# A change to a kernel

A Trainium2 kernel in Tile for eight cores. Each change is traced through the code before it is run; then its result is given, and at the end why.

## The inputs

From the reference program:

~~~python
D_MODEL = 1024
BATCH = 1
SEQ = 2048
DEPTH = 1
CHUNK = 64
N_META = 16
META_PAD = CHUNK - N_META
GDN_HEADS = 8
GDN_DK = 128
GDN_DV = 128
GDN_CONV = 4
GDN_QK_W = GDN_HEADS * GDN_DK
GDN_V_W = GDN_HEADS * GDN_DV
SWA_HEADS = 16
SWA_KV_HEADS = 4
SWA_GROUPS = SWA_HEADS // SWA_KV_HEADS
SWA_HD = 64
SWA_Q_W = SWA_HEADS * SWA_HD
SWA_KV_W = SWA_KV_HEADS * SWA_HD
WINDOW = 128
WINDOW_CHUNKS = WINDOW // CHUNK
N_BRANCH = 2
IN_WIDTHS = (GDN_QK_W, GDN_QK_W, GDN_V_W, GDN_V_W, GDN_HEADS, GDN_HEADS,
             SWA_Q_W, SWA_KV_W, SWA_KV_W, SWA_Q_W, D_MODEL, D_MODEL)
IN_VALUE_SEGMENTS = (2, 8)
DEEPNORM_ALPHA = (2.0 * DEPTH) ** 0.25
DEEPNORM_BETA = (8.0 * DEPTH) ** -0.25
LN_EPS = 1e-5
RMS_EPS = 1e-6
L2_EPS = 1e-6
kernel_name = "hybrid_gdn_swa_sink_alibi_metatoken_deepnorm"
~~~

The reference program's inputs, by name, type and shape, before any split over the cores:

~~~text
x: bfloat16 [1, 2048, 1024]
meta_tokens: bfloat16 [16, 1024]
w_in: bfloat16 [1, 1024, 8720]
b_gate: bfloat16 [1, 2048]
conv_w: bfloat16 [1, 4, 3072]
a_log: bfloat16 [1, 8]
dt_bias: bfloat16 [1, 8]
gdn_norm_w: bfloat16 [1, 128]
sinks: bfloat16 [1, 16]
w_proj_a: bfloat16 [1, 1024, 1024]
w_proj_b: bfloat16 [1, 1024, 1024]
w_out: bfloat16 [1, 1024, 1024]
ln_w: bfloat16 [1, 1024]
ln_b: bfloat16 [1, 1024]
~~~

## The kernel

This version passes the check below. Parts that the changes do not touch are left out, as marked.

~~~python
import collections
import numpy as np
import ml_dtypes
import concourse.bass as bass
import concourse.tile as tile
from concourse import mybir
from concourse.kernels.custom_comms.mesh import tile_mesh_allgather_device, tile_mesh_alltoall_device
F32 = mybir.dt.float32
BF16 = mybir.dt.bfloat16
ACTF = mybir.ActivationFunctionType
ALU = mybir.AluOpType
AX = mybir.AxisListType
BF = ml_dtypes.bfloat16
GROUPS = [list(range(8))]
LP = 2176
UNITS = 17
NEG = -1.0e30
ALPHA = 2.0 ** 0.25
QSCALE_LN = -0.5 * float(np.log(128.0))
LEVELS = (1, 2, 4, 8, 16, 32, 64)
HALF = ((0, 9), (9, 8))
def input_shard_spec():
    return {}
def _tables():
# ... lines 25 to 37 left out
    for n, (_, nu) in enumerate(HALF):
# ... lines 39 to 53 left out
    t["metab"] = meta
    return t
def kernel(tc, ins, outs):
    nc = tc.nc
    T = {k: nc.inline_tensor(v, name="tb_" + k) for k, v in _tables().items()}
    x = ins["x"]
    w_in = ins["w_in"][0, :, :].rearrange("(ko p) n -> p ko n", p=128)
    V, S, G, PE = nc.vector, nc.scalar, nc.gpsimd, nc.tensor
    pid = nc.sync.partition_id()
    pida = nc.scalar.partition_id()
    pidv = nc.vector.partition_id()
    pidg = nc.gpsimd.partition_id()
    with (
        tc.sbuf_pool(name="const", bufs=1) as cp,
        tc.sbuf_pool(name="main", bufs=1) as mp,
        tc.sbuf_pool(name="wts", bufs=2) as wp,
        tc.sbuf_pool(name="rot", bufs=2) as rp,
        tc.psum_pool(name="psA", bufs=2) as psA,
        tc.psum_pool(name="psB", bufs=4) as psB,
        tc.psum_pool(name="psC", bufs=2) as psC,
    ):
        def bank(dtype=F32, n=512):
            return psB.tile([128, n], dtype, tag="g", name="gbank")
        def cload(name, shape, src, dt=F32, eng=None):
            tl = cp.tile(shape, dt, tag=name, name=name)
            (eng or nc.gpsimd).dma_start(tl[:], src)
            return tl
        ident = cload("ident", [128, 128], T["ident"][:, :], BF16, nc.sync)
        wo_ = mp.tile([128, 8, 976], BF16, name="wown", tag="wown")
        WQ, WK, WV, WZ, WQB, WKK, WZB, WVB = 0, 128, 256, 384, 512, 640, 768, 896
        w4 = w_in[:, :, 0:4096].rearrange("p ko (k n) -> p ko k n", k=4)
        def own(dst, src, n):
            nc.scalar.dma_start(wo_[:, :, dst:dst + n], w_in[:, :, src])
        xr = []
        for b2 in range(8):
            t_ = mp.tile([128, 2, 1024], BF16, tag="big", name="xr", bufs=8)
            nc.sync.dma_start(t_[:], x[0, 256 * b2:256 * b2 + 256, :].rearrange("(t p) n -> p t n", p=128))
            xr.append(t_)
        metx = mp.tile([16, 1024], BF16, name="metx", tag="pT", bufs=2)
        nc.scalar.dma_start(metx[:], ins["meta_tokens"][:, :])
        own(WK, bass.ds(1024 + pida * 128, 128), 128)
        own(WVB + 64, bass.ds(4096, 16), 16)
        own(WVB, bass.ds(5392 + (pida // 2) * 64, 64), 64)
        own(WQ, bass.ds(pida * 128, 128), 128)
        own(WV, bass.ds(2048 + pida * 128, 128), 128)
        own(WKK, bass.ds(5136 + (pida // 2) * 64, 64), 64)
        own(WQB, bass.ds(4112 + pida * 128, 128), 128)
        own(WZ, bass.ds(3072 + pida * 128, 128), 128)
        own(WZB, bass.ds(5648 + pida * 128, 128), 128)
        pk = cp.tile([128, 128], BF16, name="pk")
        V.memset(pk[:], 0.0)
        for kind, off in ((0, 1024), (1, 0), (2, 2048)):
            nc.gpsimd.dma_start(pk[4 * kind:4 * kind + 4, :], ins["conv_w"][0, :, bass.ds(off + pidg * 128, 128)])
        nc.gpsimd.dma_start(pk[16:32, :], ins["b_gate"][0, :].rearrange("(t p) -> t p", p=128))
        nc.gpsimd.dma_start(pk[32:33, :], ins["gdn_norm_w"][:, :])
        alogb = cload("alogb", [128, 1], ins["a_log"][0:1, bass.ds(pidg, 1)].to_broadcast([128, 1]), BF16)
        dtb = cload("dtb", [128, 1], ins["dt_bias"][0:1, bass.ds(pidg, 1)].to_broadcast([128, 1]), BF16)
        tri = cload("tri", [128, 2, 128], T["tri"][:, :, :], F32)
        sel = [cload("sel%d" % n, [6 * nu, 2 * nu], T["sel%d" % n][:, :], BF16) for n, (_, nu) in enumerate(HALF)]
        cmask = cload("cmask", [128, 128], T["cmask"][:, :], BF16)
        lmask = cload("lmask", [128, 7, 128], T["lmask"][:, :, :], BF16)
        sinkb = cp.tile([128, 1], BF16, name="sinkb")
        for two in range(2):
            nc.gpsimd.dma_start(sinkb[64 * two:64 * two + 64], ins["sinks"][0:1, bass.ds(pidg * 2 + two, 1)].to_broadcast([64, 1]))
        ones1 = cp.tile([128, 1], BF16, name="ones1")
        V.memset(ones1[:], 1.0)
        onesm = cp.tile([128, 128], BF16, name="onesm")
        V.memset(onesm[:], 1.0 / 128.0)
        eps6 = cp.tile([128, 1], F32, name="eps6")
        V.memset(eps6[:], 1e-6)
        eps5 = cp.tile([128, 1], F32, name="eps5")
        V.memset(eps5[:], 1e-5)
        xT = mp.tile([128, 8, LP], BF16, name="xT", tag="xT")
        G.memset(xT[:, :, 0:112], 0.0)
        kqf = mp.tile([128, 2, LP], BF16, name="kq", tag="kq")
        G.memset(kqf[:, :, 0:112], 0.0)
        vTf = mp.tile([128, LP], BF16, name="vT", tag="vT")
        G.memset(vTf[:, 0:112], 0.0)
        kb = mp.tile([128, LP], BF16, name="kb")
        G.memset(kb[:, 0:112], 0.0)
        qb = mp.tile([128, 2048], BF16, name="qb")
        zs = mp.tile([128, 2048], BF16, name="zs")
        yb = mp.tile([128, 8, 2, 128], BF16, name="yb")
        vN = mp.tile([128, UNITS, 64], BF16, name="vN")
        bav = cp.tile([128, UNITS, 16], F32, name="bav")
        ssq = cp.tile([128, 2, UNITS], F32, name="ssq")
        def xtrans(b):
            pt = psC.tile([128, 8, 128], BF16, tag="t", name="xtp")
            if b < 0:
                for ko in range(8):
                    PE.transpose(pt[:, ko, :16], metx[:16, ko * 128:(ko + 1) * 128], ident[:16, :16])
                V.tensor_copy(xT[:, :, 112:128], pt[:, :, :16])
                return
            for ko in range(8):
                PE.transpose(pt[:, ko], xr[b // 2][:, b % 2, ko * 128:(ko + 1) * 128], ident[:])
            (V.tensor_copy if b % 2 == 0 else S.copy)(xT[:, :, 128 + 128 * b:256 + 128 * b], pt[:])
        def vba(u0, n):
            pt = psC.tile([128, 6, 80], F32, tag="t", name="vbp")
            for k in range(n):
                for ko in range(8):
                    PE.matmul(pt[:, k], xT[:, ko, 128 * (u0 + k):128 * (u0 + k) + 128], wo_[:, ko, WVB:WVB + 80], start=ko == 0, stop=ko == 7)
            S.copy(vN[:, u0:u0 + n], pt[:, :n, 0:64])
            V.tensor_copy(bav[:, u0:u0 + n], pt[:, :n, 64:80])
        def proj512(woff, g):
            pm = psA.tile([128, 512], F32, tag="mm", name="pm")
            for ko in range(8):
                PE.matmul(pm[:], wo_[:, ko, woff:woff + 128], xT[:, ko, 128 + 512 * g:640 + 512 * g], start=ko == 0, stop=ko == 7)
            return pm
        raws = {}
        def proj_kqv(g, kind):
            n = 528 if g == 0 else 512
            base = 112 if g == 0 else 128 + 512 * g
            raw = mp.tile([128, 532], BF16, tag=("T1", "U1", "U2")[kind], name="raw", bufs=2)
            if g == 0:
                pp = psC.tile([128, 16], F32, tag="t", name="prep")
                for ko in range(8):
                    PE.matmul(pp[:], wo_[:, ko, (WK, WQ, WV)[kind]:(WK, WQ, WV)[kind] + 128], xT[:, ko, 112:128], start=ko == 0, stop=ko == 7)
                V.memset(raw[:, 0:3], 0.0)
                S.copy(raw[:, 3:19], pp[:])
            else:
                prev = raws[kind]
                V.tensor_copy(raw[:, 0:3], prev[0][:, prev[1]:prev[1] + 3])
            raws[kind] = (raw, n)
            pm = proj512((WK, WQ, WV)[kind], g)
            S.copy(raw[:, 3 + n - 512:3 + n], pm[:])
            acc = mp.tile([128, 528], F32, tag="acc", name="acc", bufs=2)
            V.tensor_scalar(acc[:, :n], raw[:, 0:n], pkT[:, 4 * kind:4 * kind + 1], None, ALU.mult)
            for jj in range(1, 4):
                V.scalar_tensor_tensor(acc[:, :n], raw[:, jj:jj + n], pkT[:, 4 * kind + jj:4 * kind + jj + 1], acc[:, :n], ALU.mult, ALU.add)
            dst = vTf[:, base:base + n] if kind == 2 else kqf[:, kind, base:base + n]
            S.activation(dst, acc[:, :n], ACTF.Silu)
        def norms(g):
            u0, n = (0, 5) if g == 0 else (1 + 4 * g, 4)
            ps = psC.tile([128, 2, 5], F32, tag="t", name="pss")
            for kind in range(2):
                sq = mp.tile([128, 640], BF16, tag="pp", name="sq", bufs=2)
                kv_ = kqf[:, kind, 128 * u0:128 * (u0 + n)]
                G.tensor_tensor(sq[:, :128 * n], kv_, kv_, ALU.mult)
                for k in range(n):
                    PE.matmul(ps[:, kind, k:k + 1], sq[:, 128 * k:128 * k + 128], ones1[:], start=True, stop=True)
            V.tensor_copy(ssq[:, :, u0:u0 + n], ps[:, :, :n])
        fill = collections.deque()
        def run(gen, rate=1.0):
            due = 0.0
            for _ in gen:
                due += rate
                while due >= 1.0:
                    due -= 1.0
                    if fill:
                        fill.popleft()()
        def merge(a, b):
            done = [False, False]
            while not all(done):
                for n, g_ in enumerate((a, b)):
                    if not done[n]:
                        try:
                            next(g_)
                            yield
                        except StopIteration:
                            done[n] = True
        def drain(keep=0):
            while len(fill) > keep:
                fill.popleft()()
        G.tensor_copy(wo_[:, :, WKK + 64:WKK + 128], wo_[:, :, WKK:WKK + 64])
        for b in range(16):
            xtrans(b)
            if b == 0:
                pkp = psC.tile([128, 128], BF16, tag="t", name="pkp")
                PE.transpose(pkp[:], pk[:], ident[:])
                pkT = cp.tile([128, 128], F32, name="pkT")
                V.tensor_copy(pkT[:], pkp[:])
                bgh = cp.tile([128, 16], F32, name="bgh")
                V.tensor_scalar(bgh[:], pkT[:, 16:32], 0.5, None, ALU.mult)
                xtrans(-1)
            if b % 4 == 3:
                g = b // 4
                proj_kqv(g, 0)
                vba(*((0, 5) if g == 0 else (1 + 4 * g, 4)))
                if g > 0:
                    norms(g - 1)
                proj_kqv(g, 1)
                proj_kqv(g, 2)
        ea = cp.tile([128, 1], F32, name="ea")
        S.activation(ea[:], alogb[:], ACTF.Exp)
        dtf = cp.tile([128, 1], F32, name="dtf")
        V.tensor_copy(dtf[:], dtb[:])
        y = cp.tile([128, 2, UNITS], F32, name="y_sp")
        V.tensor_scalar(y[:, 0], bav[:, :, bass.ds(pidv, 1)].rearrange("p u o -> p (u o)"), -1.0, None, ALU.mult)
        V.tensor_scalar(y[:, 1], bav[:, :, bass.ds(pidv + 8, 1)].rearrange("p u o -> p (u o)"), dtf[:], None, ALU.add)
        ya = cp.tile([128, 2, UNITS], F32, name="ya_sp")
        V.scalar_tensor_tensor(ya[:], y[:], -1.0, y[:], ALU.mult, ALU.max)
        S.activation(ya[:], ya[:], ACTF.Exp, scale=-1.0)
        S.activation(ya[:], ya[:], ACTF.Ln, bias=1.0)
        V.scalar_tensor_tensor(ya[:], y[:], 0.0, ya[:], ALU.max, ALU.add)
        gb = cp.tile([128, 2, UNITS], F32, name="gb")
        V.tensor_scalar(gb[:, 0], ya[:, 0], -1.0, None, ALU.mult)
        V.tensor_scalar(gb[:, 1], ya[:, 1], ea[:], -1.0, ALU.mult, ALU.mult)
        ps_gc = psC.tile([128, 2, UNITS], F32, tag="t", name="ps_gc")
        PE.matmul(ps_gc[:, 0], tri[:, 0], gb[:, 1], start=True, stop=True)
        PE.matmul(ps_gc[:, 1], tri[:, 1], gb[:, 1], start=True, stop=True)
        gc = cp.tile([128, 2, UNITS], F32, name="gc")
        V.tensor_copy(gc[:], ps_gc[:])
        S32 = cp.tile([128, 128], F32, name="S32")
        hs = [dict(), dict()]
        def factors(hf):
            u0, nu = HALF[hf]
            us = slice(u0, u0 + nu)
            lnn = cp.tile([128, 2, nu], F32, name=f"lnn{hf}")
            S.activation(lnn[:], ssq[:, :, us], ACTF.Ln, bias=eps6[:])
            V.tensor_scalar(lnn[:, 0], lnn[:, 0], -0.5, None, ALU.mult)
            V.tensor_scalar(lnn[:, 1], lnn[:, 1], -0.5, QSCALE_LN, ALU.mult, ALU.add)
            col = cp.tile([128, nu], F32, name=f"col{hf}")
            V.tensor_tensor(col[:], lnn[:, 0], gc[:, 0, us], ALU.subtract)
            rw = cp.tile([128, nu, 2], F32, name=f"rw{hf}")
            fl = cp.tile([128, 4, nu], F32, name=f"fl{hf}")
            V.tensor_tensor(fl[:, 0], lnn[:, 0], gc[:, 0, us], ALU.add)
            V.tensor_tensor(fl[:, 0], fl[:, 0], gb[:, 0, us], ALU.add)
            V.tensor_copy(rw[:, :, 0], fl[:, 0])
            V.tensor_tensor(rw[:, :, 1], lnn[:, 1], gc[:, 0, us], ALU.add)
            V.tensor_copy(fl[:, 1], gb[:, 0, us])
            V.tensor_tensor(fl[:, 2], col[:], gc[:, 1, us], ALU.add)
            V.tensor_copy(fl[:, 3], gc[:, 1, us])
            fac = cp.tile([128, 4, nu], F32, name=f"fac{hf}")
            S.activation(fac[:], fl[:], ACTF.Exp)
            w = 2 * nu
            w3 = cp.tile([128, 3, w], BF16, name=f"w3{hf}")
            rwf = rw[:].rearrange("p u b -> p (u b)")
            res = cp.tile([128, w], F32, name=f"res{hf}")
            V.tensor_copy(w3[:, 0], rwf)
            V.tensor_tensor(res[:], rwf, w3[:, 0], ALU.subtract)
            V.tensor_copy(w3[:, 1], res[:])
            V.tensor_tensor(w3[:, 2], res[:], w3[:, 1], ALU.subtract)
            ps_r = psC.tile([128, 128], BF16, tag="t", name="ps_r")
            PE.transpose(ps_r[:3 * w], w3[:].rearrange("p a b -> p (a b)"), ident[:])
            rT = cp.tile([3 * w, 128], BF16, name=f"rT{hf}")
            V.tensor_copy(rT[:], ps_r[:3 * w])
            hs[hf].update(col=col, fac=fac, rT=rT, w=w)
        def gram(hf):
# ... lines 292 to 295 left out
            ba = mp.tile([128, 9, 2, 128], BF16, name="ba", tag="big", bufs=8)
            R = mp.tile([128, 9, 256], BF16, name="R", tag="big", bufs=8)
            qk_ = mp.tile([128, 2, 9, 128], BF16, name="qk_", tag="big", bufs=8)
# ... lines 299 to 301 left out
            for b0 in starts:
# ... lines 303 to 312 left out
                ee = rp.tile([128, 2, 256], BF16, tag="ee", name="ee", bufs=2)
# ... lines 314 to 317 left out
            for b0 in range(nu % 2, nu, 4):
# ... lines 319 to 321 left out
                eq = rp.tile([128, 512], BF16, tag="ee", name="eq", bufs=2)
# ... lines 323 to 325 left out
            for b0, n in (((0, 5), (5, 4)) if nu == 9 else ((0, 4), (4, 4))):
                pk_ = psC.tile([128, 8, 128], BF16, tag="t", name="pk_")
                pv_ = psC.tile([128, 8, 128], BF16, tag="t", name="pv_")
# ... lines 329 to 332 left out
                def sc(m):
                    return d["fac"][:, m, b0:b0 + n].unsqueeze(2).to_broadcast([128, n, 128])
# ... lines 335 to 338 left out
        def inverse(hf):
# ... lines 340 to 346 left out
            def new(nm, st, bufs=2):
                tag = f"{nm}{st['i'] if nu == 9 else st['i'] + 1}"
                return mp.tile([128, st["n"], 128], BF16, tag="acc" if tag == "T2" else tag, name=nm, bufs=bufs)
            def mk(st, lv):
                n = st["n"]
                M = new("M", st, 1)
                G.tensor_tensor(M[:], ba[:, st["b"]:st["b"] + n, 0], lmask[:, lv].unsqueeze(1).to_broadcast([128, n, 128]), ALU.mult)
                return M
            def v3(ap, n):
                return ap[:, :n * 128].rearrange("p (a b) -> p a b", b=128)
            for st in grp:
                n = st["n"]
                M = mk(st, 0)
                U = new("U", st, 2)
                G.tensor_tensor(U[:], M[:], ident[:].unsqueeze(1).to_broadcast([128, n, 128]), ALU.add)
                pt = psC.tile([128, 8, 128], BF16, tag="t", name="ptT")
                for k in range(n):
                    PE.transpose(pt[:, k], U[:, k], ident[:])
                Tm = new("T", st, 2)
                S.copy(Tm[:], pt[:, :n])
                st.update(U=U, T=Tm)
                yield
            for lv in range(1, 7):
                for st in grp:
                    if lv >= st["L"]:
                        continue
                    n = st["n"]
                    M = mk(st, lv)
                    py = bank()
                    for k in range(n):
                        PE.matmul(py[:, k * 128:(k + 1) * 128], M[:, k], st["T"][:, k], start=True, stop=True)
                    Y = new("Y", st, 1)
                    S.copy(Y[:], v3(py, n))
                    st["Y"] = Y
                    yield
                for st in grp:
                    if lv >= st["L"]:
                        continue
                    n = st["n"]
                    Y, U, Tm = st["Y"], st["U"], st["T"]
                    pu = bank()
                    for k in range(n):
                        PE.matmul(pu[:, k * 128:(k + 1) * 128], Y[:, k], U[:, k], start=True, stop=True)
                    U2 = new("U", st, 2)
                    V.tensor_tensor(U2[:], v3(pu, n), U[:], ALU.add)
                    if lv < st["L"] - 1:
                        pT = bank()
                        for k in range(n):
                            PE.matmul(pT[:, k * 128:(k + 1) * 128], U[:, k], Y[:, k], start=True, stop=True)
                        T2 = new("T", st, 2)
                        V.tensor_tensor(T2[:], v3(pT, n), Tm[:], ALU.add)
                        st["T"] = T2
                    st["U"] = U2
                    yield
            uw = mp.tile([128, 9, 256], BF16, name="uw", tag="big", bufs=8)
            d["uw"] = uw
            for st in grp:
                for k0 in range(0, st["n"], 2):
                    n2 = min(2, st["n"] - k0)
                    p2 = bank()
                    b = st["b"] + k0
                    for k in range(n2):
# ... lines 409 to 413 left out
        yaT = [mp.tile([128, 8, 128], BF16, name=f"yaT{h}") for h in range(2)]
        st_ = {}
        def scan(hf):
            if hf == 0:
                st_["Sb"] = mp.tile([128, UNITS, 128], BF16, name="Sb", tag="vT")
# ... lines 419 to 422 left out
            qm = mp.tile([128, 2, 9, 128], BF16, name="qm", tag="big", bufs=8)
# ... lines 424 to 432 left out
            for i in range(nu):
# ... lines 434 to 445 left out
                if u % 4 == 0 and u > 0:
                    g4 = (u - 4) // 4
                    i0 = i - 3
                    po = bank()
                    for k in range(4):
                        o_ = po[:, k * 128:(k + 1) * 128]
                        PE.matmul(o_, uw[:, i0 + k, 0:128], ba[:, i0 + k, 1], start=True, stop=False)
                        PE.matmul(o_, Sb[:, u - 3 + k], qe[:, i0 + k], start=False, stop=True)
                    os_ = rp.tile([128, 512], BF16, tag="os_", name="os_", bufs=1)
                    S.activation(os_[:], po[:], ACTF.Square)
                    pr_ = bank()
                    PE.matmul(pr_[:], onesm[:], os_[:], start=True, stop=True)
                    rr = rp.tile([128, 512], F32, tag="rr", name="rr", bufs=1)
                    S.activation(rr[:], pr_[:], ACTF.Ln, bias=eps6[:])
                    S.activation(rr[:], rr[:], ACTF.Exp, scale=-0.5)
                    rz = rr
                    G.tensor_tensor(rz[:], rr[:], zs[:, 512 * g4:512 * g4 + 512], ALU.mult)
                    V.tensor_tensor(yaT[hf][:, 4 * (g4 % 2):4 * (g4 % 2) + 4].rearrange("p a b -> p (a b)"), po[:], rz[:], ALU.mult)
                    yield
        def f_kk(g):
            def f():
                if g == 0:
                    pp = psC.tile([128, 16], F32, tag="t", name="prep")
                    for ko in range(8):
                        PE.matmul(pp[:], wo_[:, ko, WKK:WKK + 128], xT[:, ko, 112:128], start=ko == 0, stop=ko == 7)
                    S.copy(kb[:, 112:128], pp[:])
                pm = proj512(WKK, g)
                S.copy(kb[:, 128 + 512 * g:640 + 512 * g], pm[:])
            return f
        def f_qb(g):
            def f():
                pm = proj512(WQB, g)
                S.copy(qb[:, 512 * g:512 * g + 512], pm[:])
            return f
        def f_kqv(g, kind):
            return lambda: proj_kqv(g, kind)
        def f_z(g):
            def f():
                pm = proj512(WZ, g)
                S.activation(zs[:, 512 * g:512 * g + 512], pm[:], ACTF.Silu)
                V.tensor_scalar(zs[:, 512 * g:512 * g + 512], zs[:, 512 * g:512 * g + 512], pkT[:, 32:33], None, ALU.mult)
            return f
        def f_zb(g):
            def f():
                pm = proj512(WZB, g)
                S.activation(yb[:, 4 * (g % 2):4 * (g % 2) + 4, g // 2], pm[:].rearrange("p (a b) -> p a b", a=4), ACTF.Silu)
            return f
        xo = mp.tile([128, 8, 2, 128], BF16, name="xo", tag="xo")
        gt = mp.tile([128, 16, 256], BF16, name="gt")
        gw = {}
        def gload(t):
            w = wp.tile([128, 8, 512], BF16, tag="w", name="w")
            nc.sync.dma_start(w[:], w_in[:, :, 6672 + 512 * t:7184 + 512 * t])
            gw[t] = w
        def f_gate(t, g2):
            def f():
                if t == 0 and g2 == 0:
                    for h in range(2):
                        V.tensor_copy(xo[:, :, h], xT[:, :, bass.ds(pidv * 128 + (128 + 1024 * h), 128)])
                w = gw[t]
                pm = psA.tile([128, 512], F32, tag="mm", name="pm")
                for k in range(2):
                    ct = t * 4 + g2 + k
                    for ko in range(8):
                        PE.matmul(pm[:, k * 256:k * 256 + 256], w[:, ko, (g2 + k) * 128:(g2 + k + 1) * 128], xo[:, ko].rearrange("p a b -> p (a b)"), start=ko == 0, stop=ko == 7)
                    S.activation(gt[:, ct], pm[:, k * 256:k * 256 + 256], ACTF.Tanh, scale=0.5, bias=bgh[:, ct:ct + 1])
                if g2 == 2 and t < 2:
                    gload(t + 2)
            return f
        sw = {}
        def swa_setup():
            bqf = mp.tile([128, 2, 4, 208], F32, name="bq", tag="kq")
            bqs = [bqf[:, i] for i in range(2)]
            metab = mp.tile([128, 32, 16], F32, name="metab")
            band = mp.tile([128, 192], F32, name="band")
            nc.sync.dma_start(band[:], T["band"][bass.ds(pid, 1), :, :].rearrange("o p c -> (o p) c"))
            nc.sync.dma_start(metab[:], T["metab"][bass.ds(pid, 1), :, :, :].rearrange("o p c a -> (o p) c a"))
            for t_ in bqs:
                G.tensor_copy(t_[:, :, 0:192], band[:].unsqueeze(1).to_broadcast([128, 4, 192]))
            sinkf = mp.tile([128, 1], F32, name="sinkf")
            V.tensor_copy(sinkf[:], sinkb[:])
            vS = mp.tile([128, 16, 64], BF16, name="vS")
            vQ = mp.tile([80, 2, 16, 64], BF16, name="vQ")
            nc.sync.dma_start(vS[0:64, :, :], vN[64:128, 0:16, :])
            nc.sync.dma_start(vS[64:128, :, :], vN[0:64, 1:17, :])
            nc.sync.dma_start(vQ[0:64, 0], vN[0:64, 1:17, :])
            nc.sync.dma_start(vQ[0:64, 1], vN[64:128, 1:17, :])
            for e in range(2):
                nc.sync.dma_start(vQ[64:80, e], vN[112:128, 0:1, :].to_broadcast([16, 16, 64]))
            sw.update(bqs=bqs, metab=metab, sinkf=sinkf, vS=vS, vQ=vQ)
        sq_st = {}
        def swa_scores(q, bi):
            def f():
                bq, metab, sinkf = sw["bqs"][bi], sw["metab"], sw["sinkf"]
                if q == 0:
                    V.tensor_scalar(bq[:, 0, 0:128], bq[:, 0, 0:128], 8.0 * NEG, None, ALU.add)
                    V.tensor_scalar(bq[:, 1, 0:64], bq[:, 1, 0:64], 8.0 * NEG, None, ALU.add)
                G.tensor_copy(bq[:, :, 192:208], metab[:, 4 * q:4 * q + 4])
                mx = rp.tile([128, 4], F32, tag="mx", name="mx")
                sc = mp.tile([128, 4, 208], F32, tag="sc", name="sc", bufs=2)
                for k2 in range(0, 4, 2):
                    ps = bank()
                    for k in range(2):
                        c0 = 4 * q + k2 + k
                        for two in range(2):
                            rows = slice(64 * two, 64 * two + 64)
                            lq = qb[rows, 64 * c0:64 * c0 + 64]
                            PE.matmul(ps[rows, 208 * k:208 * k + 192], lq, kb[rows, 64 * c0:64 * c0 + 192], start=True, stop=True)
                            PE.matmul(ps[rows, 208 * k + 192:208 * k + 208], lq, kb[rows, 112:128], start=True, stop=True)
                    for k in range(2):
                        V.tensor_tensor_reduce(sc[:, k2 + k], ps[:, 208 * k:208 * k + 208], bq[:, k2 + k], 0.125, sinkf[:], ALU.add, ALU.max, mx[:, k2 + k:k2 + k + 1])
                sq_st[q] = (mx, sc)
            return f
        def swa_exp(q):
            def f():
                mx, sc = sq_st[q]
                nm = rp.tile([128, 4], F32, tag="nm", name="nm")
                V.tensor_scalar(nm[:], mx[:], -1.0, None, ALU.mult)
                sm = rp.tile([128, 4], F32, tag="sm", name="sm")
                es = rp.tile([128, 4], F32, tag="es", name="es")
                S.activation(es[:], mx[:], ACTF.Exp, scale=-1.0, bias=sw["sinkf"][:])
                pp = mp.tile([128, 4, 208], BF16, tag="pp", name="pp", bufs=2)
                for k in range(4):
                    S.activation(pp[:, k], sc[:, k], ACTF.Exp, bias=nm[:, k:k + 1], accum_out=sm[:, k:k + 1])
                V.tensor_tensor(sm[:], sm[:], es[:], ALU.add)
                V.reciprocal(sm[:], sm[:])
                for k in range(4):
                    V.tensor_scalar(pp[:, k], pp[:, k], sm[:, k:k + 1], None, ALU.mult)
                sq_st[q] = pp
            return f
        def swa_pv(q):
            def f():
                pp = sq_st[q]
                pt = psC.tile([128, 8, 128], BF16, tag="t", name="ptP")
                for k in range(4):
                    PE.transpose(pt[:, k], pp[:, k, 0:128], ident[:])
                    PE.transpose(pt[:80, 4 + k], pp[:, k, 128:208], ident[:])
                pT = mp.tile([128, 8, 128], BF16, tag="pT", name="pT", bufs=2)
                S.copy(pT[:, 0:4], pt[:, 0:4])
                V.tensor_copy(pT[:80, 4:8], pt[:80, 4:8])
                po = bank()
                for k in range(4):
                    c0 = 4 * q + k
                    vp = vN[:, c0 // 2] if c0 % 2 == 0 else sw["vS"][:, c0 // 2]
                    vq = sw["vQ"][:, c0 % 2, c0 // 2]
                    for two in range(2):
                        rows = slice(64 * two, 64 * two + 64)
                        PE.matmul(po[rows, k * 64:k * 64 + 64], vp, pT[:, k, rows], start=True, stop=False)
                        PE.matmul(po[rows, k * 64:k * 64 + 64], vq, pT[:80, 4 + k, rows], start=False, stop=True)
                h, dd = divmod(2 * q, 8)
                V.tensor_tensor(yb[:, dd:dd + 2, h], po[:, 0:256].rearrange("p (a b) -> p a b", a=2), yb[:, dd:dd + 2, h], ALU.mult)
            return f
        wpb = ins["w_proj_b"][0, :, :].rearrange("(ko p) n -> p ko n", p=128)
        wpa = ins["w_proj_a"][0, :, :].rearrange("(ko p) n -> p ko n", p=128)
        wpo = ins["w_out"][0, :, :].rearrange("(ko p) n -> p ko n", p=128)
        for g in range(4):
            fill.append(f_kk(g))
        gload(0)
        gload(1)
        fill.popleft()()
        norms(3)
        fill.popleft()()
        factors(0)
        factors(1)
        fill.popleft()()
        for g in range(4):
            fill.append(f_qb(g))
        run(gram(0), 0.5)
        run(gram(1), 0.5)
        drain()
        for g in range(4):
            fill.append(f_z(g))
        for g in range(4):
            fill.append(f_zb(g))
        for t in range(4):
            for g2 in (0, 2):
                fill.append(f_gate(t, g2))
        swa_setup()
        run(inverse(0), 0.45)
        drain()
        order = [1, 2, 3, 4, 5, 6, 7, 0]
        for n, q in enumerate(order):
            fill.append(swa_scores(q, n % 2))
            fill.append(swa_exp(q))
            if n > 0:
                fill.append(swa_pv(order[n - 1]))
        fill.append(swa_pv(0))
        yaI = [mp.tile([128, 8, 128], BF16, name=f"yaI{h}") for h in range(2)]
        def scan0():
            yield from scan(0)
            tile_mesh_alltoall_device(tc, yaI[0][:], yaT[0][:], replica_groups=GROUPS)
        run(merge(inverse(1), scan0()), 0.5)
        drain()
        ybI = mp.tile([128, 8, 256], BF16, name="ybI", tag="xo")
        tile_mesh_alltoall_device(tc, ybI[:], yb[:].rearrange("p d h i -> p d (h i)"), replica_groups=GROUPS)
        big = mp.tile([128, 8 * LP], BF16, name="late_big", tag="xT")
        every = big[:, 0:8192].rearrange("p (r n) -> p r n", r=8)
        wo2 = [big[:, 8192 + 4096 * t:12288 + 4096 * t].rearrange("p (ko n) -> p ko n", ko=8) for t in range(2)]
        lb = mp.tile([128, 7808], BF16, name="late_b", tag="wown")
        lnw, lnb = lb[:, 0:1024], lb[:, 1024:2048]
# ... lines 646 to 648 left out
        for t in range(2):
            w = wp.tile([128, 8, 512], BF16, tag="w", name="w")
# ... lines 651 to 659 left out
        def f_projb(t, g2):
            def f():
                pm = psA.tile([128, 512], F32, tag="mm", name="pm")
                for k in range(2):
                    for ko in range(8):
                        PE.matmul(pm[:, k * 256:k * 256 + 256], wb[t][:, ko, (g2 + k) * 128:(g2 + k + 1) * 128], ybI[:, ko], start=ko == 0, stop=ko == 7)
                ct = t * 4 + g2
                V.scalar_tensor_tensor(mixb[:, ct:ct + 2].rearrange("p a h b -> p (a h b)"), gt[:, 8 + ct:10 + ct].rearrange("p a b -> p (a b)"), 1.0, pm[:], ALU.add, ALU.mult)
                if g2 == 2:
                    w = wp.tile([128, 8, 512], BF16, tag="w", name="w")
                    nc.sync.dma_start(w[:], wpa[:, :, 512 * t:512 * t + 512])
                    wa.append(w)
            return f
        def tail(h):
            rsd = mp.tile([128, 1024], F32, name="rsd", tag="sc", bufs=2)
            S.activation(rsd[:], xown[:, h], ACTF.Copy, scale=ALPHA)
            mix = mp.tile([128, 8, 128], BF16, name="mix", tag="pT", bufs=2)
            for t in range(2):
                pm = psA.tile([128, 512], F32, tag="mm", name="pm")
# ... lines 679 to 681 left out
                m1 = mp.tile([128, 4, 128], BF16, tag="pp", name="m1", bufs=2)
# ... lines 683 to 685 left out
            st = cp.tile([128, 2, 6], F32, tag="st", name="st")
            for t in range(2):
                pm = psA.tile([128, 512], F32, tag="mm", name="pm")
                for ko in range(8):
                    PE.matmul(pm[:], mix[:, ko], wo2[t][:, ko], start=ko == 0, stop=ko == 7)
                V.scalar_tensor_tensor(rsd[:, 512 * t:512 * t + 512], pm[:], 0.5, rsd[:, 512 * t:512 * t + 512], ALU.mult, ALU.add)
                V.bn_stats(st[:, t], rsd[:, 512 * t:512 * t + 512])
                yield
            mv = cp.tile([128, 2], F32, tag="mv", name="mv")
            V.bn_aggr(mv[:], st[:])
            rs = cp.tile([128, 1], F32, tag="rs", name="rs")
            S.activation(rs[:], mv[:, 1:2], ACTF.Ln, bias=eps5[:])
            S.activation(rs[:], rs[:], ACTF.Exp, scale=-0.5)
            fin = mp.tile([128, 1024], BF16, name="fin", tag="pT", bufs=2)
            V.scalar_tensor_tensor(rsd[:], rsd[:], mv[:, 0:1], lnw, ALU.subtract, ALU.mult)
            V.scalar_tensor_tensor(fin[:], rsd[:], rs[:], lnb, ALU.mult, ALU.add)
            tile_mesh_allgather_device(tc, every, fin[:], "R p f -> S p R f", replica_groups=GROUPS)
            ov = outs[0][0, 1024 * h:1024 * h + 1024, :].rearrange("(r p) n -> p r n", p=128)
            for r in range(0, 8, 2):
                nc.sync.dma_start(ov[:, r:r + 2], every[:, r:r + 2])
            yield
        for t in range(2):
            for g2 in (0, 2):
                fill.append(f_projb(t, g2))
        t0 = tail(0)
        fill.extend([lambda: next(t0, None)] * 6)
# ... lines 712 to 716 left out
~~~

## The check

Each version is built for the chip and then run in the instruction-level simulator with its race detector on. The run must end, and the outputs must be finite and agree with the reference within bounds. A version can fail by a data race, a semaphore race, a deadlock, NaN or inf, wrong values, a read of memory that it has not written, or a refusal by the build. The simulator fills memory that was never written with NaN and refuses most reads of bytes that still belong to an earlier tile. Tile gives a tile its slot at its first write; tiles of one tag take their slots in the order in which the code first writes them, while other ready work may be reordered; a deadlock over slots is found when the kernel is built. The race detector takes semaphore waits and drains, with what follows from them, as order. Queue order serves between TensorE's matmuls and transposes, except in the row-tile case below; on another engine it does not order a compute instruction's write after an earlier compute instruction's read, whatever the distance. It also counts as data races, when nothing orders them, two engines on one PSUM bank and 32-partition quadrant, reads included; two matmuls from different row tiles of one tiling mode into one bank and quadrant; and two Pool instructions in which different Q7 cores both read or both write the same 16 partitions, the cores being counted from each operand's start partition. A wait on an engine's compute instruction covers its earlier compute instructions. Most reads of SBUF or PSUM bytes last written under another tensor's name are refused, padding included.

## Change 1, to the kernel above

~~~diff
--- before.py
+++ after.py
@@ -60,7 +60,6 @@
     w_in = ins["w_in"][0, :, :].rearrange("(ko p) n -> p ko n", p=128)
     V, S, G, PE = nc.vector, nc.scalar, nc.gpsimd, nc.tensor
     pid = nc.sync.partition_id()
-    pida = nc.scalar.partition_id()
     pidv = nc.vector.partition_id()
     pidg = nc.gpsimd.partition_id()
     with (
@@ -78,28 +77,29 @@
             tl = cp.tile(shape, dt, tag=name, name=name)
             (eng or nc.gpsimd).dma_start(tl[:], src)
             return tl
-        ident = cload("ident", [128, 128], T["ident"][:, :], BF16, nc.sync)
+        xT = mp.tile([128, 8, LP], BF16, name="xT", tag="xT")
         wo_ = mp.tile([128, 8, 976], BF16, name="wown", tag="wown")
         WQ, WK, WV, WZ, WQB, WKK, WZB, WVB = 0, 128, 256, 384, 512, 640, 768, 896
-        w4 = w_in[:, :, 0:4096].rearrange("p ko (k n) -> p ko k n", k=4)
         def own(dst, src, n):
-            nc.scalar.dma_start(wo_[:, :, dst:dst + n], w_in[:, :, src])
-        xr = []
-        for b2 in range(8):
-            t_ = mp.tile([128, 2, 1024], BF16, tag="big", name="xr", bufs=8)
-            nc.sync.dma_start(t_[:], x[0, 256 * b2:256 * b2 + 256, :].rearrange("(t p) n -> p t n", p=128))
-            xr.append(t_)
-        metx = mp.tile([16, 1024], BF16, name="metx", tag="pT", bufs=2)
-        nc.scalar.dma_start(metx[:], ins["meta_tokens"][:, :])
-        own(WK, bass.ds(1024 + pida * 128, 128), 128)
+            nc.sync.dma_start(wo_[:, :, dst:dst + n], w_in[:, :, src])
+        def xload(t0, n):
+            nc.sync.dma_start_transpose(xT[:, :, 128 + t0:128 + t0 + n], x[0, t0:t0 + n, :])
+        xload(0, 256)
+        nc.sync.dma_start_transpose(xT[:, :, 112:128], ins["meta_tokens"][:, :])
+        own(WK, bass.ds(1024 + pid * 128, 128), 128)
+        xload(256, 256)
+        own(WQ, bass.ds(pid * 128, 128), 128)
+        own(WV, bass.ds(2048 + pid * 128, 128), 128)
         own(WVB + 64, bass.ds(4096, 16), 16)
-        own(WVB, bass.ds(5392 + (pida // 2) * 64, 64), 64)
-        own(WQ, bass.ds(pida * 128, 128), 128)
-        own(WV, bass.ds(2048 + pida * 128, 128), 128)
-        own(WKK, bass.ds(5136 + (pida // 2) * 64, 64), 64)
-        own(WQB, bass.ds(4112 + pida * 128, 128), 128)
-        own(WZ, bass.ds(3072 + pida * 128, 128), 128)
-        own(WZB, bass.ds(5648 + pida * 128, 128), 128)
+        own(WVB, bass.ds(5392 + (pid // 2) * 64, 64), 64)
+        xload(512, 512)
+        own(WKK, bass.ds(5136 + (pid // 2) * 64, 64), 64)
+        xload(1024, 512)
+        own(WQB, bass.ds(4112 + pid * 128, 128), 128)
+        xload(1536, 512)
+        own(WZ, bass.ds(3072 + pid * 128, 128), 128)
+        own(WZB, bass.ds(5648 + pid * 128, 128), 128)
+        ident = cload("ident", [128, 128], T["ident"][:, :], BF16)
         pk = cp.tile([128, 128], BF16, name="pk")
         V.memset(pk[:], 0.0)
         for kind, off in ((0, 1024), (1, 0), (2, 2048)):
@@ -117,13 +117,8 @@
             nc.gpsimd.dma_start(sinkb[64 * two:64 * two + 64], ins["sinks"][0:1, bass.ds(pidg * 2 + two, 1)].to_broadcast([64, 1]))
         ones1 = cp.tile([128, 1], BF16, name="ones1")
         V.memset(ones1[:], 1.0)
-        onesm = cp.tile([128, 128], BF16, name="onesm")
-        V.memset(onesm[:], 1.0 / 128.0)
         eps6 = cp.tile([128, 1], F32, name="eps6")
         V.memset(eps6[:], 1e-6)
-        eps5 = cp.tile([128, 1], F32, name="eps5")
-        V.memset(eps5[:], 1e-5)
-        xT = mp.tile([128, 8, LP], BF16, name="xT", tag="xT")
         G.memset(xT[:, :, 0:112], 0.0)
         kqf = mp.tile([128, 2, LP], BF16, name="kq", tag="kq")
         G.memset(kqf[:, :, 0:112], 0.0)
@@ -132,21 +127,11 @@
         kb = mp.tile([128, LP], BF16, name="kb")
         G.memset(kb[:, 0:112], 0.0)
         qb = mp.tile([128, 2048], BF16, name="qb")
-        zs = mp.tile([128, 2048], BF16, name="zs")
+        zs = mp.tile([128, 16, 128], BF16, name="zs")
         yb = mp.tile([128, 8, 2, 128], BF16, name="yb")
         vN = mp.tile([128, UNITS, 64], BF16, name="vN")
         bav = cp.tile([128, UNITS, 16], F32, name="bav")
         ssq = cp.tile([128, 2, UNITS], F32, name="ssq")
-        def xtrans(b):
-            pt = psC.tile([128, 8, 128], BF16, tag="t", name="xtp")
-            if b < 0:
-                for ko in range(8):
-                    PE.transpose(pt[:, ko, :16], metx[:16, ko * 128:(ko + 1) * 128], ident[:16, :16])
-                V.tensor_copy(xT[:, :, 112:128], pt[:, :, :16])
-                return
-            for ko in range(8):
-                PE.transpose(pt[:, ko], xr[b // 2][:, b % 2, ko * 128:(ko + 1) * 128], ident[:])
-            (V.tensor_copy if b % 2 == 0 else S.copy)(xT[:, :, 128 + 128 * b:256 + 128 * b], pt[:])
         def vba(u0, n):
             pt = psC.tile([128, 6, 80], F32, tag="t", name="vbp")
             for k in range(n):
@@ -215,24 +200,22 @@
             while len(fill) > keep:
                 fill.popleft()()
         G.tensor_copy(wo_[:, :, WKK + 64:WKK + 128], wo_[:, :, WKK:WKK + 64])
-        for b in range(16):
-            xtrans(b)
-            if b == 0:
-                pkp = psC.tile([128, 128], BF16, tag="t", name="pkp")
-                PE.transpose(pkp[:], pk[:], ident[:])
-                pkT = cp.tile([128, 128], F32, name="pkT")
-                V.tensor_copy(pkT[:], pkp[:])
-                bgh = cp.tile([128, 16], F32, name="bgh")
-                V.tensor_scalar(bgh[:], pkT[:, 16:32], 0.5, None, ALU.mult)
-                xtrans(-1)
-            if b % 4 == 3:
-                g = b // 4
-                proj_kqv(g, 0)
-                vba(*((0, 5) if g == 0 else (1 + 4 * g, 4)))
-                if g > 0:
-                    norms(g - 1)
-                proj_kqv(g, 1)
-                proj_kqv(g, 2)
+        pkp = psC.tile([128, 128], BF16, tag="t", name="pkp")
+        PE.transpose(pkp[:], pk[:], ident[:])
+        pkT = cp.tile([128, 128], F32, name="pkT")
+        V.tensor_copy(pkT[:], pkp[:])
+        bgh = cp.tile([128, 16], F32, name="bgh")
+        V.tensor_scalar(bgh[:], pkT[:, 16:32], 0.5, None, ALU.mult)
+        nwh = cp.tile([128, 1], F32, name="nwh")
+        V.tensor_scalar(nwh[:], pkT[:, 32:33], 0.5, None, ALU.mult)
+        for g in range(4):
+            proj_kqv(g, 0)
+            if g > 0:
+                norms(g - 1)
+            proj_kqv(g, 1)
+            proj_kqv(g, 2)
+            vba(*((0, 5) if g == 0 else (1 + 4 * g, 4)))
+        norms(3)
         ea = cp.tile([128, 1], F32, name="ea")
         S.activation(ea[:], alogb[:], ACTF.Exp)
         dtf = cp.tile([128, 1], F32, name="dtf")
@@ -244,6 +227,10 @@
         V.scalar_tensor_tensor(ya[:], y[:], -1.0, y[:], ALU.mult, ALU.max)
         S.activation(ya[:], ya[:], ACTF.Exp, scale=-1.0)
         S.activation(ya[:], ya[:], ACTF.Ln, bias=1.0)
+        lnna = cp.tile([128, 2, UNITS], F32, name="lnna")
+        S.activation(lnna[:], ssq[:], ACTF.Ln, bias=eps6[:])
+        V.tensor_scalar(lnna[:, 0], lnna[:, 0], -0.5, None, ALU.mult)
+        V.tensor_scalar(lnna[:, 1], lnna[:, 1], -0.5, QSCALE_LN, ALU.mult, ALU.add)
         V.scalar_tensor_tensor(ya[:], y[:], 0.0, ya[:], ALU.max, ALU.add)
         gb = cp.tile([128, 2, UNITS], F32, name="gb")
         V.tensor_scalar(gb[:, 0], ya[:, 0], -1.0, None, ALU.mult)
@@ -258,10 +245,7 @@
         def factors(hf):
             u0, nu = HALF[hf]
             us = slice(u0, u0 + nu)
-            lnn = cp.tile([128, 2, nu], F32, name=f"lnn{hf}")
-            S.activation(lnn[:], ssq[:, :, us], ACTF.Ln, bias=eps6[:])
-            V.tensor_scalar(lnn[:, 0], lnn[:, 0], -0.5, None, ALU.mult)
-            V.tensor_scalar(lnn[:, 1], lnn[:, 1], -0.5, QSCALE_LN, ALU.mult, ALU.add)
+            lnn = lnna[:, :, us]
             col = cp.tile([128, nu], F32, name=f"col{hf}")
             V.tensor_tensor(col[:], lnn[:, 0], gc[:, 0, us], ALU.subtract)
             rw = cp.tile([128, nu, 2], F32, name=f"rw{hf}")
@@ -357,16 +341,21 @@
             for st in grp:
                 n = st["n"]
                 M = mk(st, 0)
-                U = new("U", st, 2)
+                U = new("U", st)
                 G.tensor_tensor(U[:], M[:], ident[:].unsqueeze(1).to_broadcast([128, n, 128]), ALU.add)
                 pt = psC.tile([128, 8, 128], BF16, tag="t", name="ptT")
                 for k in range(n):
                     PE.transpose(pt[:, k], U[:, k], ident[:])
-                Tm = new("T", st, 2)
+                Tm = new("T", st)
                 S.copy(Tm[:], pt[:, :n])
                 st.update(U=U, T=Tm)
                 yield
             for lv in range(1, 7):
+                s_ = LEVELS[lv]
+                def cols(ap, odd):
+                    return ap.rearrange("p (b t s) -> p b t s", t=2, s=s_)[:, :, odd]
+                def cols3(ap, odd):
+                    return ap.rearrange("p n (b t s) -> p n b t s", t=2, s=s_)[:, :, :, odd]
                 for st in grp:
                     if lv >= st["L"]:
                         continue
@@ -384,19 +373,21 @@
                         continue
                     n = st["n"]
                     Y, U, Tm = st["Y"], st["U"], st["T"]
+                    last = lv == st["L"] - 1
                     pu = bank()
+                    def half(h):
+                        return pu[:, h * 256:h * 256 + n * 64]
+                    def upd(h):
+                        return half(h).rearrange("p (n b s) -> p n b s", n=n, s=s_)
                     for k in range(n):
-                        PE.matmul(pu[:, k * 128:(k + 1) * 128], Y[:, k], U[:, k], start=True, stop=True)
-                    U2 = new("U", st, 2)
-                    V.tensor_tensor(U2[:], v3(pu, n), U[:], ALU.add)
-                    if lv < st["L"] - 1:
-                        pT = bank()
+                        PE.matmul(half(0)[:, k * 64:(k + 1) * 64], Y[:, k], cols(U[:, k], 1), start=True, stop=True)
+                    if not last:
                         for k in range(n):
-                            PE.matmul(pT[:, k * 128:(k + 1) * 128], U[:, k], Y[:, k], start=True, stop=True)
-                        T2 = new("T", st, 2)
-                        V.tensor_tensor(T2[:], v3(pT, n), Tm[:], ALU.add)
-                        st["T"] = T2
-                    st["U"] = U2
+                            PE.matmul(half(1)[:, k * 64:(k + 1) * 64], U[:, k], cols(Y[:, k], 0), start=True, stop=True)
+                        tv = cols3(Tm[:], 0)
+                        V.tensor_tensor(tv, upd(1), tv, ALU.add)
+                    uv = cols3(U[:], 1)
+                    V.tensor_tensor(uv, upd(0), uv, ALU.add)
                     yield
             uw = mp.tile([128, 9, 256], BF16, name="uw", tag="big", bufs=8)
             d["uw"] = uw
@@ -449,18 +440,21 @@
                     po = bank()
                     for k in range(4):
                         o_ = po[:, k * 128:(k + 1) * 128]
-                        PE.matmul(o_, uw[:, i0 + k, 0:128], ba[:, i0 + k, 1], start=True, stop=False)
-                        PE.matmul(o_, Sb[:, u - 3 + k], qe[:, i0 + k], start=False, stop=True)
-                    os_ = rp.tile([128, 512], BF16, tag="os_", name="os_", bufs=1)
-                    S.activation(os_[:], po[:], ACTF.Square)
-                    pr_ = bank()
-                    PE.matmul(pr_[:], onesm[:], os_[:], start=True, stop=True)
-                    rr = rp.tile([128, 512], F32, tag="rr", name="rr", bufs=1)
-                    S.activation(rr[:], pr_[:], ACTF.Ln, bias=eps6[:])
-                    S.activation(rr[:], rr[:], ACTF.Exp, scale=-0.5)
-                    rz = rr
-                    G.tensor_tensor(rz[:], rr[:], zs[:, 512 * g4:512 * g4 + 512], ALU.mult)
-                    V.tensor_tensor(yaT[hf][:, 4 * (g4 % 2):4 * (g4 % 2) + 4].rearrange("p a b -> p (a b)"), po[:], rz[:], ALU.mult)
+                        PE.matmul(o_, ba[:, i0 + k, 1], uw[:, i0 + k, 0:128], start=True, stop=False)
+                        PE.matmul(o_, qe[:, i0 + k], Sb[:, u - 3 + k], start=False, stop=True)
+                    ss = rp.tile([128, 4], F32, tag="ss", name="ss")
+                    for k in range(4):
+                        jk = rp.tile([128, 128], BF16, tag="jk", name="jk")
+                        S.activation(jk[:], po[:, k * 128:(k + 1) * 128], ACTF.Square, scale=128.0 ** -0.5, accum_out=ss[:, k:k + 1])
+                    rr = rp.tile([128, 4], F32, tag="rr", name="rr")
+                    G.tensor_scalar(rr[:], ss[:], 1e-6, -0.5, ALU.add, ALU.pow)
+                    yt = rp.tile([128, 4, 128], BF16, tag="yt", name="yt", bufs=1)
+                    for k in range(4):
+                        V.scalar_tensor_tensor(yt[:, k], po[:, k * 128:(k + 1) * 128], rr[:, k:k + 1], zs[:, 4 * g4 + k], ALU.mult, ALU.mult)
+                    pt = psC.tile([128, 8, 128], BF16, tag="t", name="ptY")
+                    for k in range(4):
+                        PE.transpose(pt[:, k], yt[:, k], ident[:])
+                    S.activation(yaT[hf][:, 4 * (g4 % 2):4 * (g4 % 2) + 4], pt[:, 0:4], ACTF.Identity, scale=nwh[:])
                     yield
         def f_kk(g):
             def f():
@@ -481,14 +475,20 @@
             return lambda: proj_kqv(g, kind)
         def f_z(g):
             def f():
-                pm = proj512(WZ, g)
-                S.activation(zs[:, 512 * g:512 * g + 512], pm[:], ACTF.Silu)
-                V.tensor_scalar(zs[:, 512 * g:512 * g + 512], zs[:, 512 * g:512 * g + 512], pkT[:, 32:33], None, ALU.mult)
+                pm = psA.tile([128, 512], F32, tag="mm", name="pm")
+                for k in range(4):
+                    for ko in range(8):
+                        PE.matmul(pm[:, k * 128:(k + 1) * 128], xT[:, ko, 128 * (4 * g + k + 1):128 * (4 * g + k + 2)], wo_[:, ko, WZ:WZ + 128], start=ko == 0, stop=ko == 7)
+                th = rp.tile([128, 512], BF16, tag="ee", name="th", bufs=2)
+                S.activation(th[:], pm[:], ACTF.Tanh, scale=0.5)
+                V.scalar_tensor_tensor(zs[:, 4 * g:4 * g + 4].rearrange("p a b -> p (a b)"), th[:], 1.0, pm[:], ALU.add, ALU.mult)
             return f
         def f_zb(g):
             def f():
                 pm = proj512(WZB, g)
-                S.activation(yb[:, 4 * (g % 2):4 * (g % 2) + 4, g // 2], pm[:].rearrange("p (a b) -> p a b", a=4), ACTF.Silu)
+                th = rp.tile([128, 512], BF16, tag="ee", name="th", bufs=2)
+                S.activation(th[:], pm[:], ACTF.Tanh, scale=0.5)
+                V.scalar_tensor_tensor(yb[:, 4 * (g % 2):4 * (g % 2) + 4, g // 2], th[:].rearrange("p (a b) -> p a b", a=4), 1.0, pm[:].rearrange("p (a b) -> p a b", a=4), ALU.add, ALU.mult)
             return f
         xo = mp.tile([128, 8, 2, 128], BF16, name="xo", tag="xo")
         gt = mp.tile([128, 16, 256], BF16, name="gt")
@@ -570,7 +570,7 @@
                 V.tensor_tensor(sm[:], sm[:], es[:], ALU.add)
                 V.reciprocal(sm[:], sm[:])
                 for k in range(4):
-                    V.tensor_scalar(pp[:, k], pp[:, k], sm[:, k:k + 1], None, ALU.mult)
+                    V.tensor_scalar(pp[:, k], pp[:, k], sm[:, k:k + 1], 0.5, ALU.mult, ALU.mult)
                 sq_st[q] = pp
             return f
         def swa_pv(q):
@@ -600,29 +600,20 @@
         wpo = ins["w_out"][0, :, :].rearrange("(ko p) n -> p ko n", p=128)
         for g in range(4):
             fill.append(f_kk(g))
+            fill.append(f_qb(g))
         gload(0)
         gload(1)
-        fill.popleft()()
-        norms(3)
         fill.popleft()()
         factors(0)
         factors(1)
         fill.popleft()()
-        for g in range(4):
-            fill.append(f_qb(g))
         run(gram(0), 0.5)
-        run(gram(1), 0.5)
+        run(gram(1), 0.4)
         drain()
+        swa_setup()
         for g in range(4):
             fill.append(f_z(g))
-        for g in range(4):
             fill.append(f_zb(g))
-        for t in range(4):
-            for g2 in (0, 2):
-                fill.append(f_gate(t, g2))
-        swa_setup()
-        run(inverse(0), 0.45)
-        drain()
         order = [1, 2, 3, 4, 5, 6, 7, 0]
         for n, q in enumerate(order):
             fill.append(swa_scores(q, n % 2))
@@ -630,11 +621,15 @@
             if n > 0:
                 fill.append(swa_pv(order[n - 1]))
         fill.append(swa_pv(0))
+        run(inverse(0), 0.6)
+        for t in range(4):
+            for g2 in (0, 2):
+                fill.append(f_gate(t, g2))
         yaI = [mp.tile([128, 8, 128], BF16, name=f"yaI{h}") for h in range(2)]
         def scan0():
             yield from scan(0)
             tile_mesh_alltoall_device(tc, yaI[0][:], yaT[0][:], replica_groups=GROUPS)
-        run(merge(inverse(1), scan0()), 0.5)
+        run(merge(inverse(1), scan0()), 0.4)
         drain()
         ybI = mp.tile([128, 8, 256], BF16, name="ybI", tag="xo")
         tile_mesh_alltoall_device(tc, ybI[:], yb[:].rearrange("p d h i -> p d (h i)"), replica_groups=GROUPS)
@@ -694,12 +689,11 @@
             mv = cp.tile([128, 2], F32, tag="mv", name="mv")
             V.bn_aggr(mv[:], st[:])
             rs = cp.tile([128, 1], F32, tag="rs", name="rs")
-            S.activation(rs[:], mv[:, 1:2], ACTF.Ln, bias=eps5[:])
-            S.activation(rs[:], rs[:], ACTF.Exp, scale=-0.5)
+            G.tensor_scalar(rs[:], mv[:, 1:2], 1e-5, -0.5, ALU.add, ALU.pow)
             fin = mp.tile([128, 1024], BF16, name="fin", tag="pT", bufs=2)
             V.scalar_tensor_tensor(rsd[:], rsd[:], mv[:, 0:1], lnw, ALU.subtract, ALU.mult)
             V.scalar_tensor_tensor(fin[:], rsd[:], rs[:], lnb, ALU.mult, ALU.add)
-            tile_mesh_allgather_device(tc, every, fin[:], "R p f -> S p R f", replica_groups=GROUPS)
+            tile_mesh_allgather_device(tc, every, fin[:], "R p f -> S p R f", replica_groups=GROUPS, stream="out")
             ov = outs[0][0, 1024 * h:1024 * h + 1024, :].rearrange("(r p) n -> p r n", p=128)
             for r in range(0, 8, 2):
                 nc.sync.dma_start(ov[:, r:r + 2], every[:, r:r + 2])
~~~

### Trace

1. The hunks in the diff's order.
 - `pida` goes; all `own` loads move to `nc.sync`.
 - `xr`, `metx` and the `xtrans` PE transposes go. `xload` writes `xT` by `dma_start_transpose`. `ident` moves to the gpsimd queue.
 - `onesm` and `eps5` go; `zs` becomes `[128, 16, 128]`.
 - The projection loop loses `xtrans`, gains `nwh`, moves `vba` after the projections and `norms(3)` forward.
 - `lnna` replaces the per-half `lnn`.
 - `inverse` updates `U` and `T` in place, with both products in one bank `pu`.
 - `scan`'s output is token-major: `ss`, `jk`, `rr`, `yt`, `ptY`, `nwh`.
 - `f_z`, `f_zb` use Tanh, with `th` under tag `ee`; `pp` gains 0.5.
 - The fill order and rates change; `swa_setup` moves up.
 - `tail`: `rs` by pow on Pool; the all-gather gets `stream="out"`.

2. Removed names. `pida`, `w4`, `xr`, `metx`, `onesm`, `eps5` have no surviving use in the printed lines. The left-out lines could hold one and cannot be read.

3. Transposing loads. Is `xT` covered? Rows 0 to 255 go to columns 128 to 383, then 256 at 384, 512 at 640, 512 at 1152, 512 at 1664, ending at 2176 = `LP`. Meta goes to 112:128, and `G.memset(xT[:, :, 0:112], 0.0)` fills the rest. Every byte has one writer under the name `xT`.

4. Are the transposes legal? The Trainium skill's DMA page asks for an HWDGE issuer, SBUF destination, 2-byte dtype, partition counts in multiples of 16 and 32-byte alignment. The issuer is `nc.sync`; `x` reached a BF16 tile by an HWDGE DMA before, which cannot cast, so it is bf16. Row counts are 256, 512 and 16. Byte offsets are 112*2 = 224 = 7*32 and 256, 768, 1280, 2304, 3328, all multiples of 32; the `ko` pitch 4352 is 136*32. The three-dimensional destination `[128, 8, n]` for `[n, 1024]` matches `(ko p)` order; whether the builder takes that form is not settled by any line.

5. Could two transposing streams overlap? All are issued from `nc.sync`, one stream, and Tile keeps transposes apart from collectives and remote sends. That closes.

6. Projection loop. `proj_kqv(0, 0)` needs `pkT`, which is written before the loop. `nwh = 0.5 * pkT[:, 32:33]`, column 32 being `gdn_norm_w` by channel. `norms(0)` covers units 0 to 4, then 5 to 8, 9 to 12, and `norms(3)` 13 to 16. `lnna` reads all 17 columns after `norms(3)`, so no column is unwritten. `bav` is filled by four `vba` calls (5+4+4+4 = 17) before `y` reads it.

7. `inverse`: is a half-column update enough? In `factors` the row factor `rw` holds beta and is transposed into `rT`, so the later token lies along the free axis: `ba[s, t]` is nonzero for t > s, an upper matrix. The fill of `ba` is left out, but this orientation follows from `col` and `rw`. At a level with block s, M has rows in even blocks and columns in odd ones. `Y^T U` equals U M U, nonzero only in odd column blocks: `cols(U[:, k], 1)` is right. `U^T Y` is its transpose, nonzero only in even column blocks: `cols(Y[:, k], 0)` is right.

8. Trips of that loop. At lv = 1, s_ = 2: 32 pairs, 64 columns. At lv = 3, s_ = 8: 8 pairs, 64. At lv = 6, s_ = 64: 1 pair, 64. With n at most 4 (the old code put n*128 in a 512 bank), `half(0)` is 0:256 and `half(1)` 256:512. On the last level `half(1)` is neither written nor read. `s_` and `pu` are read by the helpers before the next rebinding.

9. In-place order. Both sets of matmuls read `U` and `Y` before the vector writes to `tv` and `uv`; Tile tracks those write-after-read pairs. Is `pu` spoiled by `start=True` clears? Each product is a single start-and-stop matmul, and the PSUM page of the Trainium skill says a clear touches bits, not data. The vector reads share the bank with PE writes, which Tile serialises by bank. The moving operand is `[128, b, s]` against a flat 64-column output; element counts agree, and no printed line shows a refusal of unequal ranks.

10. `scan`. New lhsT `ba[:, i0 + k, 1]` and rhs `uw[..., 0:128]` give `[t, dv]`, the transpose of the old product; `qe` against `Sb` likewise. In one bank, group k ends before group k+1 starts, so clearing the bank's bits loses no open sum. `Square` with scale 128^-0.5 sums to the mean square; four trips write all four columns of `ss`.

11. Operands there. `G.tensor_scalar(rr[:], ss[:], 1e-6, -0.5, ALU.add, ALU.pow)` reads and writes SBUF only, so the Pool ban on PSUM does not apply. The Trainium skill does not say whether pow runs on Pool. The vector op has one PSUM tensor, `po`; `rr` is a pointer scalar. ScalarE and VectorE both read `po`'s bank, and Tile orders same-bank pairs of two engines. The `yt` transpose writes bf16 to `ptY` in even unit-step runs, and the Identity copy with `scale=nwh[:]` lands as `[dv, token]`, the old `yaT` layout.

12. Factors of two. `zs` = (tanh(x/2)+1)x = 2 silu, cancelled by `nwh`. `yb` is 2 silu, cancelled by 0.5 in `pp`. The column base 128*(4g+k+1) is the unit that `zs[:, 4 * g4 + k]` pairs with u = 4*g4+1+k. The values agree.

13. Fill order. Is `zs` written before `scan(0)` reads it? The z and zb entries are the first 8 of 32. Nine units in groups of at most four give at least 3 groups. Even if one group stops early, there are 40 yields, and 40*0.6 is about 24 pops, more than 8. `drain()` after the two `gram` runs empties every `f_kk` and `f_qb`, so `kb` and `qb` precede the scores.

14. Slots. `bqf` takes tag `kq` after `gram`, the last reader of `kqf`. `th` uses `ee` at 1024 bytes, the same size, after `gram`. The `T` and `U` tags now take fewer tiles. `ptY` in `psC` is requested while `po` holds a `psB` slot, but the work ahead of it in `psC` does not wait on `po`; no cycle is found. SBUF shrinks: `os_`, the 2 KiB `rr`, `onesm` and the second `lnn` outweigh `jk` and `yt`.

15. Tail. `rs` is Pool on SBUF, with positive variance plus 1e-5. `stream="out"` separates the gather from the all-to-alls; both gathers stay on one stream, `every` is distinct from `ybI` and `yaI`, and Tile orders the `ov` reads before the second gather. The helper's body is not printed.

16. Weighing. No certain fault was found. The riskiest new access is the in-place half update, closed by the upper orientation and by `tv = cols3(Tm[:], 0)` agreeing with `cols(Y[:, k], 0)`. The remaining doubt is builder acceptance: transpose shape, matmul rank, Pool pow. The forecast is a pass, with refusal as the main alternative.

Verdict before the run: it passes the check (chance of passing: 75 in 100).

### Result

The version was refused by the build.

~~~text
AssertionError: tensor_scalar on nc.gpsimd: op0=add and op1=pow must each be one of bypass, add, subtract, mult, max, min, is_equal, is_gt, is_ge, is_le, is_lt, the Pool engine's TENSOR_SCALAR op set (neuron-cc: NCC_IXCG966 "Instruction engine check failed (Pool)"; a bit-vector op pair is a Vector-engine-only form there, NCC_IBIR766). not_equal and the bit-vector ops run on nc.vector.tensor_scalar; divide, pow, mod and abs_max on neither engine's tensor_scalar
~~~

## Trying a fix

The message refuses a `tensor_scalar` on `nc.gpsimd` whose op0 is add and op1 is pow, and adds that pow is allowed on neither engine's `tensor_scalar`. Steps 11 and 16 left this open as a doubt. The change wrote that pair twice: for `rr` in `scan`, with 1e-6, and for `rs` in `tail`, with 1e-5. `scan` is traced first, and mending only that place would leave the same refusal for `rs`. Moving either to `V` cannot help. A repair must supply (v + eps)^-0.5 from operations that the builder takes. ScalarE's Ln with the epsilon as bias, then Exp with scale -0.5, gives it, and the earlier version used that pair. The `eps6` tile survives; `eps5`, which the change removed, returns for `rs`.

~~~diff
--- before.py
+++ after.py
@@ -120,4 +120,6 @@
         eps6 = cp.tile([128, 1], F32, name="eps6")
         V.memset(eps6[:], 1e-6)
+        eps5 = cp.tile([128, 1], F32, name="eps5")
+        V.memset(eps5[:], 1e-5)
         G.memset(xT[:, :, 0:112], 0.0)
         kqf = mp.tile([128, 2, LP], BF16, name="kq", tag="kq")
@@ -448,5 +450,6 @@
                         S.activation(jk[:], po[:, k * 128:(k + 1) * 128], ACTF.Square, scale=128.0 ** -0.5, accum_out=ss[:, k:k + 1])
                     rr = rp.tile([128, 4], F32, tag="rr", name="rr")
-                    G.tensor_scalar(rr[:], ss[:], 1e-6, -0.5, ALU.add, ALU.pow)
+                    S.activation(rr[:], ss[:], ACTF.Ln, bias=eps6[:])
+                    S.activation(rr[:], rr[:], ACTF.Exp, scale=-0.5)
                     yt = rp.tile([128, 4, 128], BF16, tag="yt", name="yt", bufs=1)
                     for k in range(4):
@@ -690,5 +693,6 @@
             V.bn_aggr(mv[:], st[:])
             rs = cp.tile([128, 1], F32, tag="rs", name="rs")
-            G.tensor_scalar(rs[:], mv[:, 1:2], 1e-5, -0.5, ALU.add, ALU.pow)
+            S.activation(rs[:], mv[:, 1:2], ACTF.Ln, bias=eps5[:])
+            S.activation(rs[:], rs[:], ACTF.Exp, scale=-0.5)
             fin = mp.tile([128, 1024], BF16, name="fin", tag="pT", bufs=2)
             V.scalar_tensor_tensor(rsd[:], rsd[:], mv[:, 0:1], lnw, ALU.subtract, ALU.mult)
~~~

Both pow instructions are gone, and exp(-0.5 ln(v + eps)) is the same value. `ss` has four written columns before Ln reads it, and Tile orders the in-place Exp. The restored `eps5` adds four bytes of data per partition, less than the removed `onesm`. The refusal came before any simulation, so later doubts stay hidden: the 16-row transposing load, the strided matmul operands, slots of `psC` and the gather's `stream`. They hold the chance down. Chance of passing: 66 in 100.

The patched version passed the check.

The patched version passed, not run on a chip. The patch cures the fault for the check: no `ALU.pow` is left in the printed lines, and no order was added beyond what its operands need. It gives up taking the two roots on Pool; they return to ScalarE, as before the change, and the rest of the change stays. The one run tested both replacements together and cannot say which line stopped the build.

## Why change 1 failed

The rule comes from the build's message alone: an op that the builder knows may still be refused for a given instruction, as `pow` is for `tensor_scalar` on the Pool and the Vector engine alike. Before the change the inverse roots stood on ScalarE as `ACTF.Ln` and `ACTF.Exp`, and the printed Pool arithmetic was `tensor_tensor` with `mult` or `add`, so this check had nothing to refuse there.

On a chip. The build refuses this version, so no program exists and nothing reaches a chip.

The trace in hindsight. Step 11 stood on the refused line in `scan`. It checked the memory, left open whether pow runs on Pool, and went on. Step 15 passed the `rs` line with "Pool on SBUF". Step 16 named "Pool pow" as a doubt, yet ranked the in-place half update as riskier and forecast a pass.

The printed code gave a warning, not proof: the passing kernel's printed lines use no `ALU.pow`, and its inverse roots go through `Ln` and `Exp`. A first use of an op on an engine deserved more weight. The list of allowed ops is nowhere in the code.

Step 14 says that `os_`, the 2 KiB `rr` and `onesm` outweigh `jk` and `yt` without a sum; the direction is right. It also counts the second `lnn` as saved, but `lnna`, with 17 columns, holds as much data as the two `lnn` tiles of 9 and 8 columns together.

No second fault showed. The patched version keeps the transposing loads, the half updates with their strided moving operands, the transposed products and `stream="out"`, so its pass settles the builder's acceptance of these, which steps 4, 9 and 16 had left open in part.

To carry over. When a change moves arithmetic to another engine, check that each ALU op is allowed for that instruction on that engine, `pow` in a `tensor_scalar` being refused on the Pool and the Vector engine alike, and count an op not used there before as an open risk of refusal rather than as closed.
